# A change to a kernel

A Trainium2 kernel in Tile. Each change is traced through the code before it is run; then its result is given, and at the end why.

## The inputs

From the reference program:

~~~python
D_MODEL = 1024
BATCH = 1
SEQ = 1024
DEPTH = 1
D_MIX = D_MODEL
ML_HEADS = 4
ML_DH = 96
ML_W = ML_HEADS * ML_DH
ML_CHUNK = 64
ML_CONV = 4
SB_HEADS = 6
SB_DH = 64
SB_W = SB_HEADS * SB_DH
SB_BLOCK = 128
S5_GROUP_CH = 16
S5_W = D_MIX - ML_W - SB_W
S5_GROUPS = S5_W // S5_GROUP_CH
S5_STATE = 64
S5_DT_MIN = 1e-3
S5_DT_MAX = 1e-1
D_FF = 2816
FFN_CONV = 3
EPS = 1e-6
IN_WIDTHS = (2 * ML_W, ML_W, ML_W, 2 * ML_HEADS, SB_W, SB_W, SB_W, S5_W)
N_IN = 4 * ML_W + 2 * ML_HEADS + 3 * SB_W + S5_W
kernel_name = 'hymba_style_mlstm_stickbreak_s5_hybrid'
_first_inputs = setup_inputs
_narrow_inputs = setup_inputs
~~~

The reference program's inputs, by name, type and shape:

~~~text
x: float32 [1, 1024, 1024]
norm_mix_g: float32 [1, 1024]
w_in: float32 [1, 1024, 2952]
ml_conv_w: float32 [1, 4, 768]
ml_conv_b: float32 [1, 768]
ml_gate_b: float32 [1, 8]
ml_out_g: float32 [1, 4, 96]
sb_q_g: float32 [1, 64]
sb_k_g: float32 [1, 64]
sb_out_g: float32 [1, 6, 64]
s5_a_re: float32 [1, 16, 64]
s5_a_im: float32 [1, 16, 64]
s5_log_dt: float32 [1, 16]
s5_b_re: float32 [1, 16, 64, 16]
s5_b_im: float32 [1, 16, 64, 16]
s5_c_re: float32 [1, 16, 16, 64]
s5_c_im: float32 [1, 16, 16, 64]
s5_d: float32 [1, 16, 16]
s5_glu_w: float32 [1, 256, 256]
s5_glu_b: float32 [1, 256]
s5_out_g: float32 [1, 256]
w_out: float32 [1, 1024, 1024]
norm_ffn_g: float32 [1, 1024]
ffn_w_up: float32 [1, 1024, 5632]
ffn_conv_w: float32 [1, 3, 2816]
ffn_w_down: float32 [1, 2816, 1024]
~~~

## The kernel

This version passes the check below. Parts that the changes do not touch are left out, as marked.

~~~python
from contextlib import ExitStack
import numpy as np
import concourse.bacc as bacc
import concourse.bass as bass
import concourse.tile as tile
from concourse import mybir
from concourse.bass_utils import run_bass_kernel_spmd
F32 = mybir.dt.float32
F32R = mybir.dt.float32r
BF16 = mybir.dt.bfloat16
I32 = mybir.dt.int32
AF = mybir.ActivationFunctionType
ALU = mybir.AluOpType
AX = mybir.AxisListType
PSUM = bass.MemoryType.PSUM
DRAM = bass.MemoryType.DRAM
P = 128
T = 1024
NT = T // P
D = 1024
KD = D // P
EPS = 1e-6
NEG = -1e30
MLH, MLD = 4, 96
SBH, SBD = 6, 64
S5G, S5H, S5P = 16, 16, 64
CH = 8
NCH = T // CH
FF = 2816
NF = FF // P
FG = 2
VO_FIRST, VO_EACH = 19.0, 3.4
GATE_AT = 6
FILL = (8,.6,.7,.5)
AHEAD, BEHIND = 3, 1
MIX_ORDER = (3, 4, 5, 6, 7, 0, 1, 2)
RELU_ACT = (1, 4, 7)
COPY_ACT = range(9)
O_QK, O_V, O_O, O_IF, O_SQ, O_SK, O_SV, O_U = 0, 768, 1152, 1536, 1544, 1928, 2312, 2696
PRM = {}
_n = 0
for _name, _w in (
    ("gmix", KD), ("gffn", KD), ("mlg", 3), ("sbg", 3), ("s5g", 2), ("glub", 2),
    ("convw", 24), ("convb", 6), ("gateb", 8), ("qg", 1), ("kg", 1), ("fconv", NF * 3),
):
    PRM[_name] = (_n, _n + _w)
    _n += _w
NPRM = _n
# ... lines 49 to 57 left out
CST = {}
_n = 0
for _name, _w in (
    ("ident", P), ("flip", P), ("sbmask", P), ("mlmask", P), ("last", P), ("triu", P), ("delta", 512),
):
    CST[_name] = (_n, _n + _w)
    _n += _w
NCST = _n
def run(steps):
    for _ in steps:
        pass
class Kernel:
    def __init__(self, ctx, tc, a, tap=None):
        self.ctx, self.tc, self.nc, self.a = ctx, tc, tc.nc, a
        self.tap = tap or (lambda name, ap: None)
        self.open = []
    def pool(self, name, bufs=1, side=None, space=None):
        st = ExitStack()
        self.open.append(st)
        kw = {} if space is None else {"space": space}
        p = st.enter_context(self.tc.tile_pool(name=name, bufs=bufs, side=side, **kw))
        return st, p
    def tt(self, out, a, b, op, eng=None):
        (eng or self.nc.vector).tensor_tensor(out=out, in0=a, in1=b, op=op)
    def mul(self, out, a, b, eng=None):
        self.tt(out, a, b, ALU.mult, eng)
    def add(self, out, a, b, eng=None):
        self.tt(out, a, b, ALU.add, eng)
    def sub(self, out, a, b, eng=None):
        self.tt(out, a, b, ALU.subtract, eng)
    def ts(self, out, a, s1, op0, s2=None, op1=None, eng=None):
        kw = {} if op1 is None else {"op1": op1}
        (eng or self.nc.vector).tensor_scalar(out=out, in0=a, scalar1=s1, scalar2=s2, op0=op0, **kw)
    def stt(self, out, a, s, b, op0, op1):
        self.nc.vector.scalar_tensor_tensor(out=out, in0=a, scalar=s, in1=b, op0=op0, op1=op1)
    def act(self, out, a, f, bias=None, scale=None):
        kw = {}
        if bias is not None:
            kw["bias"] = bias
        if scale is not None:
            kw["scale"] = scale
        self.nc.scalar.activation(out=out, in_=a, func=f, **kw)
    def rsqrt(self, y, ss, v, t, mean, eps):
        self.ts(v, ss, mean, ALU.mult, eps, ALU.add)
        self.act(t, v, AF.Ln)
        self.act(y, t, AF.Exp, scale=-0.5)
        self.stt(t, y, -0.5, y, ALU.mult, ALU.mult)
        self.mul(t, t, v)
        self.stt(y, t, 1.5, y, ALU.add, ALU.mult)
    def wunit(self, src, n, eng=None):
        with self.tc.high_priority():
            return self.wunit_(src, n, eng)
    def wunit_(self, src, n, eng):
        nc = self.nc
        raw = self.wp.tile([P, 512], F32, tag="wr", name="wr", bufs=3)
        nc.sync.dma_start(out=raw[:, :n], in_=src)
        hi = self.wp.tile([P, 512], F32R, tag="wh", name="wh", bufs=6)
        lo = self.wp.tile([P, 512], F32R, tag="wl", name="wl", bufs=6)
        self.nc.vector.tensor_copy(out=hi[:, :n], in_=raw[:, :n])
        self.sub(lo[:, :n], raw[:, :n], hi[:, :n].bitcast(F32), eng)
        return hi, lo
    def wgroup(self, src, eng=None):
        return [self.wunit(src[kp], 512, eng) for kp in range(4)]
    def mm3(self, ps, pairs):
        run(self.mm3_steps(ps, pairs))
    def mm3_steps(self, ps, pairs, n=0, of=None):
        last = (of or 3 * len(pairs)) - 1
        for (lh, ll), (rh, rl) in pairs:
            for l, r in ((lh, rh), (lh, rl), (ll, rh)):
                self.nc.tensor.matmul(out=ps, lhsT=l, rhs=r, start=n == 0, stop=n == last)
                n += 1
            yield 3 * max(0.107, ps.shape[-1] * 0.000422)
    def tok_major(self, group, N, src, evict, per=2):
        run(self.tok_units(group, N, src, evict, per))
    def tok_units(self, group, N, src, evict, per=2):
        for t in range(NT):
            ps = self.pj.tile([P, 512], F32, tag="pj", name="pj")
            pairs = []
            for k in range(KD):
                kp, k2 = divmod(k, per)
                tsl = slice(t * P, (t + 1) * P)
                csl = slice(k2 * N, (k2 + 1) * N)
                pairs.append(
                    ((src[k][0][:, tsl], src[k][1][:, tsl]), (group[kp][0][:, csl], group[kp][1][:, csl]))
                )
            yield from self.mm3_steps(ps[:, :N], pairs)
            evict(t, ps[:, :N])
    def feat_pairs(self, group, m, half, src, ks=range(KD)):
        pairs = []
        hs = slice(half * 512, half * 512 + 512)
        for k in ks:
            kp, k2 = divmod(k, 2)
            csl = slice(k2 * 256 + m * P, k2 * 256 + (m + 1) * P)
            pairs.append(
                ((group[kp][0][:, csl], group[kp][1][:, csl]), (src[k][0][:, hs], src[k][1][:, hs]))
            )
        return pairs
    def feat_units(self, group, src, evict, ks=range(KD)):
        for m in range(2):
            for half in range(2):
                ps = self.pj.tile([P, 512], F32, tag="pj", name="pj")
                yield from self.mm3_steps(ps, self.feat_pairs(group, m, half, src, ks))
                evict(m, half, ps)
    def spend(self, fill, cost):
        self.due += cost
        while self.due > 0:
            got = next(fill, None)
            if got is None:
                return
            self.due -= got
    def rstd_rows(self, S, col, R, tmp_pool, mean, dtag="rs_d"):
        nc = self.nc
        ps = self.tr.tile([P, 512], F32, tag="tr", name="tr")
        for t in range(NT):
            nc.tensor.matmul(out=ps[:, t:t + 1], lhsT=S[:, t * P:(t + 1) * P], rhs=self.ones[:, 0:1], start=True, stop=True)
        v = tmp_pool.tile([P, NT], F32, tag="rs_v", name="rs_v")
        t_ = tmp_pool.tile([P, NT], F32, tag="rs_t", name="rs_t")
        self.rsqrt(col, ps[:, :NT], v, t_, mean, EPS)
        dg = tmp_pool.tile([P, NT, P], F32, tag=dtag, name="rs_d")
        for t in range(NT):
            self.ts(dg[:, t, :], self.ident, col[:, t:t + 1], ALU.mult)
        for half in range(2):
            ps = self.tr.tile([P, 512], F32, tag="tr", name="tr")
            nc.tensor.matmul(out=ps, lhsT=self.ones, rhs=dg[:, half * 4:half * 4 + 4, :], start=True, stop=True)
            nc.scalar.copy(out=R[:, half * 512:half * 512 + 512], in_=ps)
    def run(self, upto="all"):
# ... lines 184 to 187 left out
        st_h, hp = self.pool("hT", side=L)
        st_d, self.dram = self.pool("dram", space=DRAM)
        st_tr, self.tr = self.pool("tr", bufs=2, space=PSUM)
        st_pj, self.pj = self.pool("pj", bufs=2, space=PSUM)
        st_pz, self.pz = self.pool("pz", bufs=3, space=PSUM)
        st_pv, self.pv = self.pool("pv", bufs=1, space=PSUM)
        self.st_pj, self.st_pz, self.st_pv = st_pj, st_pz, st_pv
        st_k, keep = self.pool("keep", side=Rt)
        cst = cp.tile([P, NCST], F32, name="cst")
        prm = cp.tile([P, NPRM], F32, name="prm")
        self.prm = lambda n: prm[:, PRM[n][0]:PRM[n][1]]
        C = lambda n: cst[:, CST[n][0]:CST[n][1]]
        self.ident, self.flip, self.last, self.triu = C("ident"), C("flip"), C("last"), C("triu")
        self.delta = C("delta")
        self.ones = cp.tile([P, P], F32, name="ones")
        nc.vector.memset(self.ones, 1.0)
        self.identb = cp.tile([P, P], BF16, name="identb")
        self.sbmask = cp.tile([P, P], BF16, name="sbmask")
        self.mlmask = cp.tile([P, P], BF16, name="mlmask")
        self.R = cp.tile([P, T], F32, name="R")
        self.col = cp.tile([P, NT], F32, name="col")
        hT = [(hp.tile([P, T], F32R, name=f"hh{k}"), hp.tile([P, T], F32R, name=f"hl{k}")) for k in range(KD)]
        self.hT = hT
        self.h5 = [keep.tile([P, T], F32, name=f"h5{m}") for m in range(2)]
        self.sbv = sbv = [keep.tile([P, SBH * SBD], F32, name=f"sbv{j}") for j in range(NT)]
        self.gz = keep.tile([P, NT, 8], F32, name="gz")
        st_e, ep = self.pool("s5", side=Rt)
        p5 = ep.tile([P, NP5], F32, name="p5")
        st_x, xp = self.pool("xst", side=L)
        nc.sync.dma_start(out=prm, in_=a["prm"])
        S2 = ep.tile([P, 2, T], F32, tag="AB", name="S2")
        S = [S2[:, i, :] for i in range(2)]
        ugroup = []
        gm = self.prm("gmix")
        self.act(self.col, self.ones[:, 0:NT], AF.Square)
        self.qg8 = cp.tile([P, 1], F32, name="qg8")
        self.ts(self.qg8, self.prm("qg"), SBD ** -0.5, ALU.mult)
        for k in range(KD):
            xk = xp.tile([P, T], F32, tag="xk", name="xk", bufs=KD)
            cuts = [slice(0, T)] if k else [slice(0, 512), slice(512, T)]
            if k == 0:
                ugroup.append(self.wunit_(a["w_u"][0], 512, None))
            for c in cuts:
                nc.sync.dma_start(out=xk[:, c], in_=a["xT"][k][:, c])
            if k and k % 2 == 0:
                ugroup.append(self.wunit_(a["w_u"][k // 2], 512, None))
            if k == 1:
                nc.sync.dma_start(out=p5, in_=a["p5"])
            if k == 5:
                nc.sync.dma_start(out=cst, in_=a["cst"])
            for c in cuts:
                self.act(hT[k][0][:, c], xk[:, c], AF.Copy, scale=gm[:, k:k + 1])
                self.stt(hT[k][1][:, c], xk[:, c], gm[:, k:k + 1], hT[k][0][:, c].bitcast(F32), ALU.mult, ALU.subtract)
            if k < 2:
                self.act(S[k], xk, AF.Square)
            else:
                sq = ep.tile([P, T], F32, tag=f"t{k % 2}", name="sq")
                self.act(sq, xk, AF.Square)
                self.add(S[k % 2], S[k % 2], sq, (nc.gpsimd, nc.vector)[k % 2])
        self.add(S[0], S[0], S[1])
        NV = SBH * SBD
        vgroup = []
        for k in range(KD):
            raw = self.wp.tile([P, 512], F32, tag="wr", name="wr", bufs=3)
            nc.sync.dma_start(out=raw[:, :NV + 8], in_=a["w_vg"][k])
            w = xp.tile([P, 2, 512], F32, tag="xk", name="wvg", bufs=KD)
            hi, lo = (w[:, i, :NV + 8].bitcast(F32R) for i in range(2))
            nc.vector.tensor_copy(out=hi, in_=raw[:, :NV + 8])
            self.sub(lo, raw[:, :NV + 8], hi.bitcast(F32))
            vgroup.append((hi, lo))
        nc.vector.tensor_copy(out=self.identb, in_=self.ident)
        nc.vector.tensor_copy(out=self.sbmask, in_=C("sbmask"))
# ... lines 260 to 262 left out
        for m in range(2):
            for half in range(2):
                pool, tag = (self.pv, "pv") if (m, half) == (1, 1) else (self.pz, "pz")
                ups[m, half] = pool.tile([P, 512], F32, tag=tag, name="ups")
        for k in range(KD):
            for m in range(2):
                for half in range(2):
                    (lh, ll), (rh, rl) = self.feat_pairs(ugroup, m, half, hT, [k])[0]
                    for n, (l, r) in enumerate(((lh, rh), (lh, rl), (ll, rh))):
                        nc.tensor.matmul(out=ups[m, half], lhsT=l, rhs=r, start=k == 0 and n == 0, stop=k == KD - 1 and n == 2)
        self.rstd_rows(S[0], self.col, self.R, ep, 1.0 / D, "C")
        self.tap("R", self.R)
        self.ud = self.dram.tile([2, P, T], F32, name="ud")
        for m in range(2):
            um = ep.tile([P, CH, NCH], F32, tag="DC"[m], name="um")
            for half in range(2):
                cs = slice(half * 64, half * 64 + 64)
                v = lambda ap: ap.rearrange("p (c j) -> p j c", j=CH)
                self.mul(um[:, :, cs], v(ups[m, half]), v(self.R[:, half * 512:half * 512 + 512]))
            nc.sync.dma_start(out=self.ud[m], in_=um)
        s5 = self.s5_mats(ep, *s5)
        yd = self.s5_main(ep, *s5)
        def put_v(t, ps):
            self.act(sbv[t], ps[:, :NV], AF.Copy, scale=self.col[:, t:t + 1])
            self.stt(self.gz[:, t, :], ps[:, NV:NV + 8], self.col[:, t:t + 1], self.prm("gateb"), ALU.mult, ALU.add)
        self.tok_major(vgroup, NV + 8, hT, put_v, 1)
        st_x.close()
# ... lines 290 to 294 left out
        self.vt = [vp.tile([P, MLH, MLD + 1], F32, name=f"vt{c}") for c in range(NT)]
# ... lines 296 to 307 left out
        self.sg = op.tile([P, NT, MLH * MLD], F32, name="sg")
# ... lines 309 to 320 left out
        for c, _ in enumerate(self.ml_chunks(bp)):
# ... lines 322 to 326 left out
            if c >= GATE_AT:
                next(tail, None)
                next(mix, None)
            for t in ([c] if c > GATE_AT else range(c + 1) if c == GATE_AT else ()):
                self.mul(self.sg[:, t, :].rearrange("p (h d) -> p h d", h=MLH), self.vt[t][:, :, 0:MLD], self.sg[:, t, :].rearrange("p (h d) -> p h d", h=MLH), nc.gpsimd)
        if upto == "ml":
# ... lines 333 to 335 left out
        run(tail)
        for step in mix:
            if step == "mLSTM":
                break
        st_b.close()
        st_m.close()
        run(mix)
        self.mixed((st_o, st_v, st_k))
        if upto == "x2":
            for k in range(KD):
                self.tap(f"x2{k}", self.x2[k])
            self.tap("R", self.R)
            return
        self.ffn()
    def mix_parts(self, st_h):
# ... lines 351 to 353 left out
        self.mix = mix = [(mx.tile([P, T], F32R, name=f"mh{k}"), mx.tile([P, T], F32R, name=f"ml{k}")) for k in range(KD)]
        def turned(k):
            src = [self.sg[:, t, :] for t in range(NT)] if k < 3 else self.sbv
            gain = self.prm("mlg" if k < 3 else "sbg")[:, k % 3:k % 3 + 1]
            hi, lo = mix[k]
            for half in range(2):
                cols = slice(half * 512, half * 512 + 512)
                ps = self.tr.tile([P, 512], F32, tag="tr", name="tr")
                for q in range(4):
                    nc.tensor.transpose(out=ps[:, q * P:(q + 1) * P], in_=src[half * 4 + q][:, (k % 3) * P:(k % 3 + 1) * P], identity=self.ident)
                self.act(hi[:, cols], ps, AF.Copy, scale=gain)
                self.stt(lo[:, cols], ps, gain, hi[:, cols].bitcast(F32), ALU.mult, ALU.subtract)
        for k in (3, 4, 5):
            yield k
            turned(k)
        yield "S5"
        for m in range(2):
            hi, lo = (x.rearrange("p (c j) -> p j c", j=CH) for x in mix[6 + m])
            src = self.h5[m].rearrange("p (j c) -> p j c", j=CH)
            nc.scalar.copy(out=hi, in_=src)
            self.sub(lo, src, hi.bitcast(F32))
        yield "mLSTM"
        for k in range(3):
            turned(k)
    def mixed(self, st_r):
        nc, a = self.nc, self.a
        mix = self.mix
        for st in st_r:
            st.close()
        st_x2, xp = self.pool("x2", side="right")
        self.x2 = [xp.tile([P, T], F32, name=f"x2_{k}") for k in range(KD)]
        self.g2 = [(xp.tile([P, T], F32R, name=f"gh{k}"), xp.tile([P, T], F32R, name=f"gl{k}")) for k in range(KD)]
        st_y, yp = self.pool("x2t", side="right")
        S = yp.tile([P, T], F32, name="S2")
        gf = self.prm("gffn")
        for p in range(4):
            g = self.wgroup(a["w_out"][p])
            def evict(m, half, ps):
                n = 2 * p + m
                hs = slice(half * 512, half * 512 + 512)
                res = yp.tile([P, 512], F32, tag="res", name="res", bufs=3)
                nc.sync.dma_start(out=res, in_=a["xT"][n][:, hs])
                x2 = self.x2[n][:, hs]
                self.add(x2, ps, res)
                hi, lo = self.g2[n]
                self.act(hi[:, hs], x2, AF.Copy, scale=gf[:, n:n + 1])
                self.stt(lo[:, hs], x2, gf[:, n:n + 1], hi[:, hs].bitcast(F32), ALU.mult, ALU.subtract)
                if n == 0:
                    self.act(S[:, hs], x2, AF.Square)
                else:
                    sq = yp.tile([P, 512], F32, tag="sq2", name="sq2", bufs=2)
                    self.act(sq, x2, AF.Square)
                    self.add(S[:, hs], S[:, hs], sq, nc.gpsimd)
            if p > 0:
# ... lines 408 to 410 left out
            for ks, n in ((MIX_ORDER[:5], 0), (MIX_ORDER[5:], 15)):
                for m in range(2):
                    for half in range(2):
                        if n == 0:
                            pool, tag = (self.pj, "pj") if m == 0 else (self.pz, "pz")
                            first[m, half] = pool.tile([P, 512], F32, tag=tag, name="first")
                        run(self.mm3_steps(first[m, half], self.feat_pairs(g, m, half, mix, ks), n, 24))
                        if n:
                            evict(m, half, first[m, half])
        for half in range(2):
            hs = slice(half * 512, half * 512 + 512)
            ps = self.tr.tile([P, 512], F32, tag="tr", name="tr")
            nc.tensor.matmul(out=ps, lhsT=self.ones, rhs=S[:, hs], start=True, stop=True)
            v, t_ = (yp.tile([P, 512], F32, tag=n, name=n) for n in ("rs_v", "rs_t"))
            self.rsqrt(self.R[:, hs], ps, v, t_, 1.0 / D, EPS)
        st_y.close()
        self.st_mx.close()
    def ffn(self):
        nc, a = self.nc, self.a
        for st in (self.st_pv, self.st_pz, self.st_pj):
            st.close()
        st_f, fp = self.pool("ffn", side="left")
        st_pf, pf = self.pool("pf", bufs=1, space=PSUM)
        st_pd, pd = self.pool("pd", bufs=2, space=PSUM)
        R = self.R
        cw = self.prm("fconv").rearrange("p (m i) -> p m i", i=3)
        gs = [fp.tile([P, T + 2], F32, name=f"gs{i}") for i in range(2)]
        for g_ in gs:
            nc.vector.memset(g_[:, 0:2], 0.0)
        def up(f):
            g = self.wgroup(a["w_up"][f])
            pad = gs[f % 2]
            tv = fp.tile([P, T], F32, tag="tv", name="tv", bufs=2)
            for m in range(2):
                for half in range(2):
                    hs = slice(half * 512, half * 512 + 512)
                    ps = pf.tile([P, 512], F32, tag=f"pf{m}{half}", name="pf")
                    self.mm3(ps, self.feat_pairs(g, m, half, self.g2))
                    dst = pad[:, 2 + half * 512:2 + half * 512 + 512] if m == 0 else tv[:, hs]
                    self.mul(dst, ps, R[:, hs])
            c = fp.tile([P, T], F32, tag="cv", name="cv", bufs=2)
            self.act(c, pad[:, 0:T], AF.Copy, scale=cw[:, f, 0:1])
            for i in range(1, 3):
                self.stt(c, pad[:, i:i + T], cw[:, f, i:i + 1], c, ALU.mult, ALU.add)
            self.act(c, c, AF.Silu)
            self.mul(tv, c, tv, nc.gpsimd)
            hi = fp.tile([P, T], F32R, tag="ah", name="ah", bufs=2 * FG)
            lo = fp.tile([P, T], F32R, tag="al", name="al", bufs=2 * FG)
            nc.scalar.copy(out=hi, in_=tv)
            self.sub(lo, tv, hi.bitcast(F32))
            return hi, lo
        def wdown(f):
            hi = fp.tile([P, D], F32R, tag="dh", name="dh", bufs=FG + 1)
            lo = fp.tile([P, D], F32R, tag="dl", name="dl", bufs=FG + 1)
            for half in range(2):
                hs = slice(half * 512, half * 512 + 512)
                raw = self.wp.tile([P, 512], F32, tag="wr", name="wr", bufs=3)
                nc.sync.dma_start(out=raw, in_=a["w_dn"][f][half])
                nc.vector.tensor_copy(out=hi[:, hs], in_=raw)
                self.sub(lo[:, hs], raw, hi[:, hs].bitcast(F32))
            return hi, lo
        def down(acts, ws, last):
            for n in range(KD):
                for half in range(2):
                    hs = slice(half * 512, half * 512 + 512)
                    ps = pd.tile([P, 512], F32, tag="pd", name="pd")
                    ns = slice(n * P, (n + 1) * P)
                    self.mm3(ps, [((w[0][:, ns], w[1][:, ns]), (x[0][:, hs], x[1][:, hs])) for w, x in zip(ws, acts)])
                    self.add(self.x2[n][:, hs], ps, self.x2[n][:, hs])
                    if last and n == KD - 1:
                        nc.sync.dma_start(out=a["out"][n][:, hs], in_=self.x2[n][:, hs])
                if last and n < KD - 1:
                    nc.sync.dma_start(out=a["out"][n], in_=self.x2[n])
        acts, ws, pend = [], [], None
        for f in range(NF):
            acts.append(up(f))
            ws.append(wdown(f))
            if pend is not None and len(acts) == 1:
                down(*pend, False)
                pend = None
            if len(acts) == FG:
                pend, acts, ws = (acts, ws), [], []
        down(*pend, True)
    def ml_qk(self, qp, ps):
        nc = self.nc
        cw = self.prm("convw").rearrange("p (m i) -> p m i", m=6)
        cb = self.prm("convb")
        for p in ps:
            g = self.wgroup(self.a["w_qk"][p], self.nc.gpsimd)
            raws = {}
            def evict(m2, half, ps):
                m = 2 * p + m2
                if half == 0:
                    raws[m2] = qp.tile([P, T + 3], F32, tag="raw", name="raw", bufs=2)
                    nc.vector.memset(raws[m2][:, 0:3], 0.0)
                raw = raws[m2]
                self.mul(raw[:, 3 + half * 512:3 + half * 512 + 512], ps, self.R[:, half * 512:half * 512 + 512])
                if half == 0:
                    return
                acc = qp.tile([P, T], F32, tag="cacc", name="cacc")
                self.act(acc, raw[:, 0:T], AF.Identity, scale=cw[:, m, 0:1], bias=cb[:, m:m + 1])
                for i in range(1, 4):
                    self.stt(acc, raw[:, i:i + T], cw[:, m, i:i + 1], acc, ALU.mult, ALU.add)
                nc.sync.dma_start(out=self.qkd[m * P:(m + 1) * P, :], in_=acc)
            yield from self.feat_units(g, self.hT, evict)
    def ml_load(self, mp):
        self.qk = [mp.tile([MLD, T], F32, name=f"qk{h}") for h in range(8)]
        for h in range(8):
            self.nc.sync.dma_start(out=self.qk[h], in_=self.qkd[h * MLD:(h + 1) * MLD, :])
            self.act(self.qk[h], self.qk[h], AF.Silu)
    def ml_gates(self, mp, gp):
        nc = self.nc
        sm = lambda n: mp.tile([P, NT, MLH], F32, name=n)
        flat = lambda ap: ap.rearrange("p c h -> p (c h)")
        fg, ig = self.gz[:, :, 4:8], self.gz[:, :, 0:4]
        lf, l, it = sm("lf"), sm("gl"), sm("it")
        self.stt(l, fg, -1.0, fg, ALU.mult, ALU.max)
        self.act(l, l, AF.Exp, scale=-1.0)
        self.act(l, l, AF.Ln, bias=1.0)
        self.ts(lf, fg, 0.0, ALU.min)
        self.sub(lf, lf, l)
        nc.vector.tensor_copy(out=it, in_=ig)
        b = sm("gb")
        ps = self.tr.tile([P, 512], F32, tag="tr", name="tr")
        nc.tensor.matmul(out=ps[:, 0:32], lhsT=self.triu, rhs=flat(lf), start=True, stop=True)
        nc.vector.tensor_copy(out=flat(b), in_=ps[:, 0:32])
        rows = {}
        for n, src in (("lfr", lf), ("itr", it)):
            rows[n] = gp.tile([MLH, T], F32, name=n)
            for half in range(2):
                ps = self.tr.tile([P, 512], F32, tag="tr", name="tr")
                for q in range(4):
                    nc.tensor.transpose(out=ps[0:MLH, q * P:(q + 1) * P], in_=src[:, half * 4 + q, :], identity=self.ident)
                nc.vector.tensor_copy(out=rows[n][:, half * 512:half * 512 + 512], in_=ps[0:MLH, :])
        mr = gp.tile([MLH, T], F32, name="mr")
        nc.vector.tensor_tensor_scan(out=mr, data0=rows["lfr"], data1=rows["itr"], initial=0.0, op0=ALU.add, op1=ALU.max)
        m = sm("gm")
        ps = self.tr.tile([P, 512], F32, tag="tr", name="tr")
# ... lines 549 to 552 left out
        ps = self.tr.tile([P, 512], F32, tag="tr", name="tr")
        nc.tensor.matmul(out=ps[:, 0:32], lhsT=self.last, rhs=flat(m), start=True, stop=True)
        nc.vector.tensor_copy(out=flat(ml), in_=ps[:, 0:32])
        ps = self.tr.tile([P, 512], F32, tag="tr", name="tr")
        nc.tensor.matmul(out=ps[:, 0:32], lhsT=self.last, rhs=flat(b), start=True, stop=True)
        nc.vector.tensor_copy(out=flat(bt), in_=ps[:, 0:32])
        nc.vector.memset(mprev[:, 0, :], 0.0)
        nc.vector.tensor_copy(out=mprev[:, 1:, :], in_=ml[:, 0:NT - 1, :])
        ab = gp.tile([P, NT, 100], F32, name="ab")
        nc.vector.memset(ab, 0.0)
        av, bmv = sm("av"), sm("bmv")
        self.sub(av, it, b)
        self.stt(bmv, b, -0.5 * float(np.log(MLD)), m, ALU.add, ALU.subtract)
        for at, src in ((0, av), (64, bmv)):
            hi, lo = ab[:, :, at:at + 4], ab[:, :, at + 32:at + 36]
            nc.vector.tensor_copy(out=hi.bitcast(F32R), in_=src)
            self.sub(lo.bitcast(F32R), src, hi)
        self.isc, self.em, self.ws, self.dec = sm("isc"), sm("em"), sm("ws"), sm("dec")
        self.add(self.isc, bmv, mprev)
        self.act(self.isc, self.isc, AF.Exp)
        self.act(self.em, m, AF.Exp, scale=-1.0)
        self.sub(l, bt, ml)
        self.add(self.ws, l, av)
        self.act(self.ws, self.ws, AF.Exp)
        self.add(self.dec, l, mprev)
        self.act(self.dec, self.dec, AF.Exp)
        self.al = mp.tile([100, NT, P], F32R, name="al")
        self.bmr = mp.tile([100, NT, P], F32, name="bmr")
        ones = self.al.bitcast(F32)
        nc.gpsimd.memset(ones, 0.0)
        for at in (64, 96):
            nc.gpsimd.memset(ones[at:at + 4], 1.0)
        for half in range(2):
            ps = self.tr.tile([P, 512], F32, tag="tr", name="tr")
            for q in range(4):
                nc.tensor.transpose(out=ps[0:100, q * P:(q + 1) * P], in_=ab[:, half * 4 + q, :], identity=self.ident)
            v = ps.rearrange("p (q x) -> p q x", q=4)
            for at, dst in ((0, self.al), (32, self.al), (64, self.bmr), (96, self.bmr)):
                nc.scalar.copy(out=dst[at:at + 4, half * 4:half * 4 + 4, :], in_=v[at:at + 4])
        self.rb = [mp.tile([100, MLH, P], F32R, name=f"rb{i}") for i in range(2)]
        for r in self.rb:
            nc.vector.tensor_copy(out=r.rearrange("p h t -> p (h t)"), in_=self.delta[0:100])
    def ml_vo(self, ps):
        nc = self.nc
        def put(p):
            def f(t, ps):
                o0, vcols = 0, (256, 128, 0)[p]
                lo = 256 * p
                if vcols:
                    hh, d = divmod(lo, MLD)
                    at = 0
                    while at < vcols:
                        hh, d = divmod(lo + at, MLD)
                        n = min(MLD - d, vcols - at)
                        self.act(self.vt[t][:, hh, d:d + n], ps[:, at:at + n], AF.Copy, scale=self.col[:, t:t + 1])
                        at += n
                if vcols < 256:
                    n = 256 - vcols
# ... lines 611 to 617 left out
    def ml_chunks(self, mp):
        nc = self.nc
        W = MLD + 1
        Cst = None
        ld = MLH * MLD
        for c in range(NT):
            tsl = slice(c * P, (c + 1) * P)
            q = [self.qk[h][:, tsl] for h in range(4)]
            k = [self.qk[4 + h][:, tsl] for h in range(4)]
            rb = self.rb[c % 2]
            for at in (64, 96):
                rows = slice(at, at + 4)
                self.mul(rb[rows], self.bmr[rows, c, :].unsqueeze(1).broadcast_to([4, MLH, P]),
                         self.delta[rows].rearrange("p (h t) -> p h t", h=MLH), nc.gpsimd)
            pe = self.pz.tile([P, MLH, P], F32, tag="pz", name="pz")
            nc.tensor.matmul(out=pe, lhsT=self.al[:, c, :], rhs=rb, start=True, stop=False)
            nc.tensor.matmul(out=pe, lhsT=self.identb, rhs=self.mlmask.unsqueeze(1).broadcast_to([P, MLH, P]), start=False, stop=True)
            E = mp.tile([P, MLH, P], F32, tag="E", name="E", bufs=2)
            self.act(E, pe, AF.Exp)
            pss = self.pz.tile([P, MLH, P], F32, tag="pz", name="pz")
            for h in range(4):
                nc.tensor.matmul(out=pss[:, h, :], lhsT=k[h], rhs=q[h], start=True, stop=True)
            self.mul(E, pss, E)
            pn = self.pv.tile([P, 512], F32, tag="pv", name="pv")
            pnv = pn[:, 0:MLH * W].rearrange("p (h w) -> p h w", h=MLH)
            for h in range(4):
                nc.tensor.matmul(out=pnv[:, h, :], lhsT=E[:, h, :], rhs=self.vt[c][:, h, :], start=True, stop=True)
            isc = self.isc[:, c, :].unsqueeze(2)
            nd = mp.tile([P, MLH, W], F32, tag="nd", name="nd", bufs=2)
            if c > 0:
                pi = self.pz.tile([P, 512], F32, tag="pz", name="pz")
                piv = pi[:, 0:MLH * W].rearrange("p (h w) -> p h w", h=MLH)
                for h in range(4):
                    nc.tensor.matmul(out=piv[:, h, :], lhsT=q[h], rhs=Cst[:, h, :], start=True, stop=True)
                self.mul(nd, piv, isc.broadcast_to([P, MLH, W]))
                self.add(nd, pnv, nd)
            else:
                nc.vector.tensor_copy(out=nd, in_=pnv)
            sm = lambda n: mp.tile([P, MLH], F32, tag=n, name=n, bufs=2)
# ... lines 657 to 661 left out
            h_ = mp.tile([P, MLH, MLD], F32, tag="h", name="h", bufs=2)
            self.mul(h_, nd[:, :, 0:MLD], dn.unsqueeze(2).broadcast_to([P, MLH, MLD]))
            sq = mp.tile([P, MLH, MLD], F32, tag="msq", name="msq", bufs=2)
# ... lines 665 to 672 left out
            pk = self.tr.tile([P, 512], F32, tag="tr", name="tr")
            for h in range(4):
                nc.tensor.transpose(out=pk[:, h * MLD:(h + 1) * MLD], in_=k[h], identity=self.ident[0:MLD, 0:MLD])
            kw = mp.tile([P, MLH, MLD], F32, tag="kw", name="kw", bufs=2)
            self.mul(kw, pk[:, 0:ld].rearrange("p (h d) -> p h d", h=MLH), self.ws[:, c, :].unsqueeze(2).broadcast_to([P, MLH, MLD]))
            pc = self.tr.tile([P, 512], F32, tag="tr", name="tr")
# ... lines 679 to 681 left out
            new = mp.tile([MLD, MLH, W], F32, tag="C", name="C", bufs=2)
# ... lines 683 to 690 left out
    def sb_proj(self, p):
        nc, zp = self.nc, self.zp
        g = self.wgroup(self.a["w_sqk"][p], self.nc.gpsimd)
        zq = [zp.tile([P, 256], F32, tag=f"zq{t}", name=f"zq{t}", bufs=2) for t in range(NT)]
        ss = zp.tile([P, NT, 4], F32, tag="ss", name="ss")
        def evict(t, ps):
            self.act(zq[t], ps, AF.Copy, scale=self.col[:, t:t + 1])
            sq = zp.tile([P, 256], F32, tag="zsq", name="zsq", bufs=2)
            self.mul(sq, zq[t], zq[t], nc.gpsimd)
            nc.vector.tensor_reduce(out=ss[:, t, :], in_=sq.rearrange("p (h d) -> p h d", h=4), axis=AX.X, op=ALU.add)
        yield from self.tok_units(g, 256, self.hT, evict)
        fac = zp.tile([P, NT, 4], F32, tag="fac", name="fac", bufs=2)
        v_ = zp.tile([P, NT, 4], F32, tag="fv", name="fv")
        t_ = zp.tile([P, NT, 4], F32, tag="ft", name="ft")
        self.rsqrt(fac, ss, v_, t_, 1.0 / SBD, EPS)
        self.zq[p] = zq, fac
    def sb_prep(self, pair):
# ... lines 708 to 713 left out
        mk = lambda tag, pool: pool.tile([P, T], F32R, tag=tag, name=tag)
        QH, KH, KL = (mk(n, self.zp) for n in ("QH", "KH", "KL"))
        QL = mk("QL", sp if pair % 2 else self.zp)
        kg = self.prm("kg")
        ring, tag = (self.tr, "tr") if pair else (self.pz, "pz")
        for half in range(2):
            hs = slice(half * 512, half * 512 + 512)
            for c, hi, lo, g in ((0, QH, QL, self.qg8), (1, KH, KL, kg)):
                ps = ring.tile([P, 512], F32, tag=tag, name=tag)
# ... lines 723 to 736 left out
    def attend(self, qp):
        blocks = [(i, b) for i in range(NT - 1, -1, -1) for b in range(i + 1)]
        N = len(blocks) // 4
        def fills():
            yield from self.ml_qk(qp, (0,))
            yield from self.sb_proj(2)
            yield from self.ml_qk(qp, (1, 2))
            yield from self.ml_vo((0,))
        self.qkd = self.dram.tile([8 * MLD, T], F32, name="qkd")
# ... lines 746 to 769 left out
    def sb_score(self, h, n, blocks):
# ... lines 771 to 773 left out
        for at, (i, b) in enumerate(blocks):
# ... lines 775 to 778 left out
        z = self.pz.tile([P, 512], F32, tag="pz", name="pz")
        for i, b, at, m in segs:
# ... lines 781 to 788 left out
        mk = lambda tag: sp.tile([P, 512], F32, tag=tag, name=tag, bufs=3)
# ... lines 790 to 797 left out
        for i, b, at, m in segs:
# ... lines 799 to 806 left out
    def sb_turn(self, chunk):
        nc = self.nc
        h, n, segs, rl = chunk
        ps = self.tr.tile([P, 512], F32, tag="tr", name="tr")
        for q in range(4):
            nc.tensor.transpose(out=ps[:, q * P:(q + 1) * P], in_=rl[:, q * P:(q + 1) * P], identity=self.ident)
        aT = self.sp.tile([P, 512], F32, tag="saT", name="saT", bufs=3)
        (nc.scalar.copy if n in COPY_ACT else nc.vector.tensor_copy)(out=aT, in_=ps)
        chunk.append(aT)
    def sb_values(self, chunk):
        nc = self.nc
        h, n, segs, rl, aT = chunk
        if n == 0:
            self.sb_out = self.pv.tile([P, NT, SBD], F32, tag="pv", name="pv")
        out = self.sb_out
        for i, b, at, m in segs:
# ... lines 823 to 829 left out
    def sb_norm(self, sp):
        nc = self.nc
        ss = sp.tile([P, NT, SBH], F32, name="hss")
        for t in range(NT):
            sq = sp.tile([P, SBH * SBD], F32, tag="hsq", name="hsq", bufs=2)
            self.mul(sq, self.sbv[t], self.sbv[t], nc.gpsimd)
            nc.vector.tensor_reduce(out=ss[:, t, :], in_=sq.rearrange("p (h d) -> p h d", h=SBH), axis=AX.X, op=ALU.add)
        fac, v_, t_ = (sp.tile([P, NT, SBH], F32, name=n) for n in ("hfac", "hfv", "hft"))
        self.rsqrt(fac, ss, v_, t_, 1.0 / SBD, EPS)
        for t in range(NT):
            zv = self.sbv[t].rearrange("p (h d) -> p h d", h=SBH)
            self.mul(zv, zv, fac[:, t, :].unsqueeze(2).broadcast_to([P, SBH, SBD]), nc.gpsimd)
    def exp_acc(self, ep, x, n, tag, want):
        nc = self.nc
        mk = lambda s, dt=F32: ep.tile([P, n], dt, tag=f"{tag}{s}", name=f"{tag}{s}")
# ... lines 845 to 866 left out
        return out, em1
    def cmul(self, outr, outi, ar, ai, br, bi, t1, t2, eng=None):
        self.mul(t1, ar, br, eng)
        self.mul(t2, ai, bi, eng)
        self.sub(outr, t1, t2, eng)
        self.mul(t1, ar, bi, eng)
        self.mul(t2, ai, br, eng)
        self.add(outi, t1, t2, eng)
    def s5_prep(self, ep, p5):
        nc, a = self.nc, self.a
        NP = 8
        gp = nc.gpsimd
        Q = lambda n: p5[:, P5[n][0]:P5[n][1]]
        Q3 = lambda n: Q(n).rearrange("p (q h) -> p q h", q=NP)
        sm = lambda n: ep.tile([P, NP], F32, name=n)
        big = lambda tag, n, shape=None: ep.tile(shape or [P, T], F32, tag=tag, name=n)
# ... lines 883 to 904 left out
        Pr, Pi = ep.tile([P, NP, 9], F32, name="Pr"), ep.tile([P, NP, 9], F32, name="Pi")
# ... lines 906 to 928 left out
        br, bi = ep.tile([P, NP, 16], F32, name="br"), ep.tile([P, NP, 16], F32, name="bi")
        u1, u2 = ep.tile([P, NP, 16], F32, tag="va", name="u1"), ep.tile([P, NP, 16], F32, tag="vb", name="u2")
# ... lines 931 to 936 left out
        def square(zr, zi):
            self.mul(t1, zr, zr)
            self.mul(t2, zi, zi)
            self.stt(zi, zr, 2.0, zi, ALU.mult, ALU.mult)
            self.sub(zr, t1, t2)
# ... lines 942 to 946 left out
        Prr, Pir = ep.tile([P, NP, CH], F32, name="Prr"), ep.tile([P, NP, CH], F32, name="Pir")
# ... lines 948 to 964 left out
        ta = ep.tile([P, NP, NCH // 2], F32, tag="va", name="wta")
        tb = ep.tile([P, NP, NCH // 2], F32, tag="vb", name="wtb")
# ... lines 967 to 977 left out
    def s5_mats(self, ep, Wr, Wi, r8, Zr, Zi, Hr, Hi, br, bi, dd):
        nc = self.nc
        NP = 8
        gp = nc.gpsimd
        big = lambda tag, n, shape=None: ep.tile(shape or [P, T], F32, tag=tag, name=n)
        Mr, Mi = big("C", "Mr", [P, NP, P]), big("D", "Mi", [P, NP, P])
        for src, dst in ((Zr, Mr), (Zi, Mi)):
            for q4 in range(2):
                ps = self.tr.tile([P, 512], F32, tag="tr", name="tr")
# ... lines 987 to 989 left out
        Bd = ep.tile([P, NP, 2, 32], F32, name="Bd")
# ... lines 991 to 996 left out
        for q4 in range(2):
            ps = self.tr.tile([P, 512], F32, tag="tr", name="tr")
# ... lines 999 to 1004 left out
        Kg = ep.tile([P, S5G, P], F32, tag="kg", name="Kg")
# ... lines 1006 to 1011 left out
    def s5_main(self, ep, Wr, Wi, r8, Mr, Mi, Hr, Hi, Kg):
        nc, a = self.nc, self.a
        NP = 8
        gp = nc.gpsimd
        big = lambda tag, n, shape=None: ep.tile(shape or [P, T], F32, tag=tag, name=n)
        U = big("u", "U", [P, S5G, NCH])
# ... lines 1018 to 1021 left out
        for q4 in range(2):
            ps = {}
            for c, M_ in ((0, Mr), (1, Mi)):
                ps[c] = self.tr.tile([P, 512], F32, tag="tr", name="tr")
# ... lines 1026 to 1032 left out
            va = ep.tile([P, 4, NCH], F32, tag="va", name="va")
            vb = ep.tile([P, 4, NCH], F32, tag="vb", name="vb")
# ... lines 1035 to 1037 left out
            va = ep.tile([P, 4, NCH], F32, tag="va", name="va")
            vb = ep.tile([P, 4, NCH], F32, tag="vb", name="vb")
# ... lines 1040 to 1050 left out
        for q4 in range(2):
            qs = slice(q4 * 4, q4 * 4 + 4)
            xa = ep.tile([P, 4, NCH], F32, tag="va", name="xa")
            xb = ep.tile([P, 4, NCH], F32, tag="vb", name="xb")
# ... lines 1055 to 1057 left out
            xa = ep.tile([P, 4, NCH], F32, tag="va", name="xa")
            xb = ep.tile([P, 4, NCH], F32, tag="vb", name="xb")
# ... lines 1060 to 1062 left out
        yd = self.dram.tile([2, P, T], F32, name="yd")
        yg = big("AB", "yg", [P, S5G, NCH])
        for m in range(2):
            for g2 in range(2):
                ps = self.tr.tile([P, 512], F32, tag="tr", name="tr")
# ... lines 1068 to 1081 left out
    def s5_tail(self, tp, yd):
        nc = self.nc
        gw = self.wp.tile([P, 2, 256], F32, tag="wr", name="wr", bufs=3)
# ... lines 1085 to 1088 left out
        sg = tp.tile([P, 2, T], F32, name="sg5")
        for half in range(2):
            hs = slice(half * 512, half * 512 + 512)
            for m in range(2):
                ps = self.tr.tile([P, 512], F32, tag="tr", name="tr")
# ... lines 1094 to 1102 left out
        for half in range(2):
            hs = slice(half * 512, half * 512 + 512)
            ps = self.tr.tile([P, 512], F32, tag="tr", name="tr")
# ... lines 1106 to 1112 left out
TABLE_SET = {AF.Exp: 6, AF.Ln: 6, AF.Sin: 9, AF.Gelu_apprx_tanh: 11, AF.Sigmoid: 2, AF.Silu: 18}
def place_tables(nc):
    n, have = 0, None
    for block in nc.main_func.blocks:
        todo = block.instructions
        at = 0
        while at < len(todo):
# ... lines 1120 to 1126 left out
            at += 1
def _pack(w, cols):
    w = w[:, cols]
    n = w.shape[1]
    return np.ascontiguousarray(w.reshape(4, 2, P, n).transpose(0, 2, 1, 3).reshape(4, P, 2 * n))
def _r(lo, n):
    return list(range(lo, lo + n))
def _constants():
# ... lines 1135 to 1141 left out
    last = np.zeros((P, P), np.float32)
# ... lines 1143 to 1164 left out
    prm = np.zeros((P, NPRM), f)
    def put(n, v):
        v = np.asarray(v, f).reshape(v.shape[0], -1)
        prm[:v.shape[0], PRM[n][0]:PRM[n][1]] = v
    cols = lambda v, n: v.reshape(n, P).T
# ... lines 1170 to 1183 left out
    def put5(n, v):
        p5[:v.shape[0], P5[n][0]:P5[n][1]] = v.reshape(v.shape[0], -1)
    st = lambda v: v.reshape((8, P) + v.shape[2:]).swapaxes(0, 1)
# ... lines 1187 to 1202 left out
def build(tc, aps, tap=None, upto="all"):
    with ExitStack() as ctx:
        k = Kernel(ctx, tc, aps, tap)
        k.run(upto)
        for st in reversed(k.open):
            st.close()
def kernel(**inputs):
    arrays = host(inputs)
    nc = bacc.Bacc("TRN2", target_bir_lowering=False, num_devices=1, dynamic_dma_scratch_size=1024)
    aps = {n: nc.dram_tensor(n, v.shape, F32, kind="ExternalInput").ap() for n, v in arrays.items()}
    aps["out"] = nc.dram_tensor("out", (KD, P, T), F32, kind="ExternalOutput").ap()
    with tile.TileContext(nc, schedule_with_timeline_sim=True) as tc:
        build(tc, aps)
    place_tables(nc)
    r = run_bass_kernel_spmd(nc, [arrays], core_ids=[0])
    return np.ascontiguousarray(r.results[0]["out"].reshape(D, T).T).reshape(1, T, D)
~~~

## The check

Each version is built for the chip and then run in the instruction-level simulator with its race detector on. The run must end, and the outputs must be finite and agree with the reference within bounds. A version can fail by a data race, a semaphore race, a deadlock, NaN or inf, wrong values, a read of memory that it has not written, or a refusal by the build. The simulator fills memory that was never written with NaN and refuses most reads of bytes that still belong to an earlier tile. Tile gives a tile its slot at its first write; tiles of one tag take their slots in the order in which the code first writes them, while other ready work may be reordered; a deadlock over slots is found when the kernel is built.

## Change 1, to the kernel above

~~~diff
--- before.py
+++ after.py
@@ -29,6 +29,7 @@
 FF = 2816
 NF = FF // P
 FG = 2
+EARLY = 2
 VO_FIRST, VO_EACH = 19.0, 3.4
 GATE_AT = 6
 FILL = (8,.6,.7,.5)
@@ -107,14 +108,16 @@
     def wunit(self, src, n, eng=None):
         with self.tc.high_priority():
             return self.wunit_(src, n, eng)
-    def wunit_(self, src, n, eng):
+    def wunit_(self, src, n, eng, step=512):
         nc = self.nc
         raw = self.wp.tile([P, 512], F32, tag="wr", name="wr", bufs=3)
-        nc.sync.dma_start(out=raw[:, :n], in_=src)
         hi = self.wp.tile([P, 512], F32R, tag="wh", name="wh", bufs=6)
         lo = self.wp.tile([P, 512], F32R, tag="wl", name="wl", bufs=6)
-        self.nc.vector.tensor_copy(out=hi[:, :n], in_=raw[:, :n])
-        self.sub(lo[:, :n], raw[:, :n], hi[:, :n].bitcast(F32), eng)
+        for at in range(0, n, step):
+            c = slice(at, min(at + step, n))
+            nc.sync.dma_start(out=raw[:, c], in_=src[:, c])
+            nc.vector.tensor_copy(out=hi[:, c], in_=raw[:, c])
+            self.sub(lo[:, c], raw[:, c], hi[:, c].bitcast(F32), eng)
         return hi, lo
     def wgroup(self, src, eng=None):
         return [self.wunit(src[kp], 512, eng) for kp in range(4)]
@@ -214,7 +217,6 @@
         st_e, ep = self.pool("s5", side=Rt)
         p5 = ep.tile([P, NP5], F32, name="p5")
         st_x, xp = self.pool("xst", side=L)
-        nc.sync.dma_start(out=prm, in_=a["prm"])
         S2 = ep.tile([P, 2, T], F32, tag="AB", name="S2")
         S = [S2[:, i, :] for i in range(2)]
         ugroup = []
@@ -225,10 +227,11 @@
         for k in range(KD):
             xk = xp.tile([P, T], F32, tag="xk", name="xk", bufs=KD)
             cuts = [slice(0, T)] if k else [slice(0, 512), slice(512, T)]
-            if k == 0:
-                ugroup.append(self.wunit_(a["w_u"][0], 512, None))
             for c in cuts:
                 nc.sync.dma_start(out=xk[:, c], in_=a["xT"][k][:, c])
+                if k == 0 and c.start == 0:
+                    nc.sync.dma_start(out=prm, in_=a["prm"])
+                    ugroup.append(self.wunit_(a["w_u"][0], 512, None, 256))
             if k and k % 2 == 0:
                 ugroup.append(self.wunit_(a["w_u"][k // 2], 512, None))
             if k == 1:
@@ -469,28 +472,40 @@
                 nc.vector.tensor_copy(out=hi[:, hs], in_=raw)
                 self.sub(lo[:, hs], raw, hi[:, hs].bitcast(F32))
             return hi, lo
-        def down(acts, ws, last):
+        def part(n, cols, terms):
+            w = cols.stop - cols.start
+            ps = pd.tile([P, 512], F32, tag="pd", name="pd")[:, :w]
+            ns = slice(n * P, (n + 1) * P)
+            self.mm3(ps, [((w_[0][:, ns], w_[1][:, ns]), (x[0][:, cols], x[1][:, cols])) for x, w_ in terms])
+            self.add(self.x2[n][:, cols], ps, self.x2[n][:, cols])
+        halves = (slice(0, 512), slice(512, 1024))
+        def down(acts, ws):
             for n in range(KD):
-                for half in range(2):
-                    hs = slice(half * 512, half * 512 + 512)
-                    ps = pd.tile([P, 512], F32, tag="pd", name="pd")
-                    ns = slice(n * P, (n + 1) * P)
-                    self.mm3(ps, [((w[0][:, ns], w[1][:, ns]), (x[0][:, hs], x[1][:, hs])) for w, x in zip(ws, acts)])
-                    self.add(self.x2[n][:, hs], ps, self.x2[n][:, hs])
-                    if last and n == KD - 1:
-                        nc.sync.dma_start(out=a["out"][n][:, hs], in_=self.x2[n][:, hs])
-                if last and n < KD - 1:
+                for hs in halves:
+                    part(n, hs, list(zip(acts, ws)))
+        def down_last(acts, ws):
+            terms = list(zip(acts, ws))
+            for n in range(EARLY):
+                for hs in halves:
+                    part(n, hs, terms[:-1])
+            for n in range(KD):
+                end = n == KD - 1
+                for cols in (halves[0], slice(512, 768), slice(768, 1024)) if end else halves:
+                    part(n, cols, terms[-1:] if n < EARLY else terms)
+                    if end:
+                        nc.sync.dma_start(out=a["out"][n][:, cols], in_=self.x2[n][:, cols])
+                if not end:
                     nc.sync.dma_start(out=a["out"][n], in_=self.x2[n])
         acts, ws, pend = [], [], None
         for f in range(NF):
             acts.append(up(f))
             ws.append(wdown(f))
             if pend is not None and len(acts) == 1:
-                down(*pend, False)
+                down(*pend)
                 pend = None
             if len(acts) == FG:
                 pend, acts, ws = (acts, ws), [], []
-        down(*pend, True)
+        down_last(*pend)
     def ml_qk(self, qp, ps):
         nc = self.nc
         cw = self.prm("convw").rearrange("p (m i) -> p m i", m=6)
~~~

### Trace

1. The diff, hunk by hunk.
- `EARLY = 2`: a new module constant, used only in `down_last`.
- `wunit_`: gains `step=512`. The load, the hi copy and the lo subtract now run per column slice; tags `wr` (bufs 3), `wh` and `wl` (bufs 6).
- `run`: the load of `prm` moves from before `S2` into the loop at k == 0, after the first half of `xk`. `wunit_(a["w_u"][0], 512, None, 256)` moves to the same place.
- `ffn`: `down(acts, ws, last)` becomes `part`, `down` and `down_last`; PSUM tag `pd` (bufs 2), `x2` tiles, output DMAs.
- Call sites: `down(*pend)` and `down_last(*pend)`.

2. `wunit_` with the default step. For n = 512, `range(0, 512, 512)` gives one trip with c = 0:512, so `raw[:, c]`, `src[:, c]`, `hi[:, c]` and `lo[:, c]` match the old operands. Callers pass `src[kp]` from `wgroup`, and `a["w_u"][k // 2]`. Is `src[:, c]` legal? `_pack` returns `(4, P, 2 * n)`. For `w_u`, `w_qk`, `w_sqk`, `w_out` and `w_up`, n is 256 in the feature-major use (`csl = slice(k2 * 256 + m * P, ...)`), hence 512 columns. `src[kp]` is therefore [128, 512], and the slice covers all of it. The old DMA `raw[:, :512] <- src` already required a source of that size. `host` is left out, but `_pack`'s `(4, P, 2 * n)` makes `src[kp]` two-dimensional, [P, 512]. This leaves the same accesses.

3. `wunit_` with step 256. The trips are at = 0 (c = 0:256) and at = 256 (c = 256:512). Order of first writes: `raw` by the first DMA, `hi` by the first copy, `lo` by the first subtract. Each tile is allocated once and sliced twice. Does the second DMA into `raw[:, 256:512]` conflict with the copy that reads `raw[:, 0:256]`? The columns are disjoint; any tracking coarser than bytes only adds a wait by the DMA on the vector instructions, and they do not wait on it in turn. Each copy reads only columns its own DMA wrote. The values match the unsplit form. Each 256-column run of fp32 is 1024 bytes per partition, above the 512 B line-rate minimum that the Trainium skill gives.
`eng` is None, so the subtract stays on VectorE, with three SBUF operands starting at partition 0.

4. `src[:, c]` on `a["w_u"][0]`: an AP of DRAM with shape [128, 512]; slicing gives row pitch 512, count 256. It is a plain strided DRAM source with a contiguous last dim, legal for a DMA.

5. The `prm` move. Who reads `prm` before its new load in program order? The old load stood before `gm = self.prm("gmix")`, which only builds an AP. Then comes `self.act(self.col, self.ones[:, 0:NT], AF.Square)`, which reads `ones`. Next is:
`self.ts(self.qg8, self.prm("qg"), SBD ** -0.5, ALU.mult)`
This stands before `for k in range(KD)`, and the diff context does not move it. The hunk at 225 begins at `for k in range(KD):`, and the gap between hunks holds the unchanged lines `gm = ...`, the `act` on `col`, `qg8` and `self.ts`. So in the changed program the vector instruction that reads `prm[:, PRM["qg"]]` is traced before any write to `prm`.

6. Can anything else have written those bytes first? The printed lines between `prm = cp.tile([P, NPRM], F32, name="prm")` and the `ts` show memsets of `ones` only, and the tiles `identb`, `sbmask`, `mlmask`, `R` and `col` are untouched. Lines 184 to 187 come before `prm` exists. No omitted range lies between the tile's creation and the `ts`. The only load of `prm` is the one DMA, now at k == 0 after `xk[:, 0:512]`.

7. What does that order do? Tile derives dependencies from the access history in trace order. A read traced before the write gets no read-after-write edge; instead the DMA gets a write-after-read edge on the `ts`. So the `ts` is ordered before the load. The tile gets its slot at its first write, and here its first access is a read. Either the build or trace refuses a read of a tile with no write, or the instruction runs on memory never written, which holds NaN. In both cases the fault is a read of memory never written. Had it run on, `qg8` would be NaN and scale Q in `sb_prep` through `(0, QH, QL, self.qg8)`, ending in NaN; that comes later than the read itself.

8. Could the scheduler save it by moving the `ts` behind the DMA? The write-after-read edge forbids that move. The early read is therefore certain on every schedule.

9. The remaining readers of `prm`: `gm[:, k:k + 1]` in `self.act(hT[k][0][:, c], xk[:, c], ...)` at k = 0 comes after the inner loop `for c in cuts` that holds the DMA, so it is ordered after the load. The condition `k == 0 and c.start == 0` holds once, for slice(0, 512). `ugroup` gains unit 0 at k = 0, then units 1, 2, 3 at k = 2, 4, 6: four entries in the right order. The `wr` ring of 3 is still fed in the same order.

10. `part`. `w = cols.stop - cols.start` is 512 or 256; `ps` is a view `[:, :w]` of a one-bank tile. `mm3` gets one pair (3 matmuls, start at n = 0, stop at 2) or two pairs (6 matmuls, stop at 5). `mm3_steps` yields on `ps.shape[-1]`, fine for a view. The variable `w_` in the comprehension does not shadow `w`. `terms` is `zip(acts, ws)`, so x is an activation pair and `w_` a weight pair, matching the names. The add reads one PSUM input and one SBUF input, which is legal on VectorE.

11. `down_last`. `pend` holds FG = 2 terms: f = 20 and 21. NF = 22 is even, so `pend` is set at the last trip. The earlier pending pair (18, 19) is consumed at f = 20 when `len(acts) == 1`. Early part: n = 0, 1, both halves, with `terms[:-1]`, the f = 20 term. Then n = 0, 1 add `terms[-1:]`, the f = 21 term; n = 2..7 add both. At n = 7 the columns are 0:512, 512:768 and 768:1024, covering 1024, each followed by its own store. At n < 7 one store of the whole `x2[n]` follows both halves. Every term is added once.
PSUM: `pd` takes its two slots in rotation, each released after its add, and each group opens with `start` in its own bank. Do the early groups lose anything? Their sums are already in `x2` when the bank is reused. Slots for `dh`/`dl` (FG + 1 = 3) and `ah`/`al` (4) cover the held terms: no tile is requested after f = 21.

12. Weighing. The split loads, the ordering of `ugroup` and the new tail hold arithmetically. The `prm` load has moved past a reader left in place, `self.ts(self.qg8, self.prm("qg"), ...)`, with no other writer. It is met at the start of the kernel on every schedule, before any NaN can reach an output. The forecast is a failure as a read of never-written memory, with NaN as the less likely label.

Verdict before the run: it reads memory that it has not written, or goes out of bounds (chance of passing: 3 in 100).

### Result

The version read memory that it had not written, or went out of bounds.

~~~text
RuntimeError: Attempt to read data for sbuf tensor prm_82 (id: 7) accessed memory that's uninitialized
~~~

## Trying a fix

Steps 5 to 8 of the trace found this fault: the message's sbuf tensor prm_82 is the tile `prm`, and the uninitialized read is `self.ts(self.qg8, self.prm("qg"), ...)`, left ahead of the moved load. A repair has to trace that read after the load; putting it directly behind the DMA keeps the load's new place.

~~~diff
--- before.py
+++ after.py
@@ -224,5 +224,4 @@
         self.act(self.col, self.ones[:, 0:NT], AF.Square)
         self.qg8 = cp.tile([P, 1], F32, name="qg8")
-        self.ts(self.qg8, self.prm("qg"), SBD ** -0.5, ALU.mult)
         for k in range(KD):
             xk = xp.tile([P, T], F32, tag="xk", name="xk", bufs=KD)
@@ -233,4 +232,5 @@
                     nc.sync.dma_start(out=prm, in_=a["prm"])
                     ugroup.append(self.wunit_(a["w_u"][0], 512, None, 256))
+                    self.ts(self.qg8, self.prm("qg"), SBD ** -0.5, ALU.mult)
             if k and k % 2 == 0:
                 ugroup.append(self.wunit_(a["w_u"][k // 2], 512, None))
~~~

The scaling of `qg8` is now traced after the only load of `prm`, so it waits for that DMA; every other printed reader of `prm` already follows it. `qg8` is still written once, long before `sb_prep` reads it, and no tile or pool is added. The remaining risk is a fault in the split loads or in `down_last` that this early stop hid; steps 3, 10 and 11 find none, so a pass is likely. Chance of passing: 92 in 100.

The patched version passed the check.

The pass confirms that tracing the scaling after the load removes the refused read; the patched version was not run on a chip. The patch does not put the scaling directly behind the DMA, as the text before it says, but behind the `wunit_` call that follows the DMA; what counts is that it is traced after the load. It cures the fault: `qg8` now gets the scaled `qg`, the check is untouched, and the load keeps its new place. The scaling gives up its start ahead of the loop. The split loads and `down_last` passed along with it, though no run tested either alone.

## Why change 1 failed

The deciding rule is Tile's own: a read takes its dependency from writes traced before it, and a load traced later supplies it nothing. The order of the two lines comes from the code; the message confirms the uninitialized read but does not name the reading instruction. Before the change, the early DMA of `prm` stood in front of every reader and protected the same line.

A chip would be harmed too (not run): `qg8` would be computed from whatever SBUF held, nothing printed recomputes it, and `sb_prep` pairs it with `QH` and `QL` as `g`. The lines that apply `g` are left out, so its use as the factor for Q is inferred.

The trace in hindsight. Steps 5 and 6 decided it: the reader left in front of the loop, and no omitted range between the tile and that reader.

Step 6 has a false clause: "`R` and `col` are untouched". `self.act(self.col, self.ones[:, 0:NT], AF.Square)` writes `col` before the `ts`; it does not touch `prm`, so the finding stands. Step 2 places `w_sqk` in "the feature-major use"; `sb_proj` sends it through `tok_units` with N = 256, and the width is still 512.

Step 7 left open whether the build or the run would object; the result shows a refused read of uninitialized memory. Step 8's edge from the read to the later load is inferred and not shown by the message. The clearance of `down_last` in steps 10 and 11 was not tested by the failing run; the patched version keeps that scheme with `EARLY = 2` and passed.

To carry over. When a load moves later in a Tile kernel, list every reader of that tile between its old and new place, including the unchanged lines that fall between two diff hunks.
